# A change to a kernel

A Trainium2 kernel in Tile. Each change is traced through the code before it is run; then its result is given, and at the end why.

## The inputs

From the reference program:

~~~python
D_MODEL = 1024
BATCH = 1
SEQ = 256
DEPTH = 2
HEAD_DIM = 64
MLA_HEADS = 6
MLA_NOPE = 64
MLA_ROPE = 32
MLA_V = 64
MLA_QK = MLA_NOPE + MLA_ROPE
Q_LORA = 256
KV_LORA = 128
SWA_HEADS = 6
SWA_KV_HEADS = 2
SWA_GROUP = SWA_HEADS // SWA_KV_HEADS
WINDOW = 128
SB_HEADS = 4
BLOCK = 128
NUM_BUCKETS = 32
MAX_DISTANCE = 128
D_FF = 2816
ROPE_THETA = 10000.0
EPS = 1e-6
MLA_WIDTH = MLA_HEADS * MLA_V
SWA_WIDTH = SWA_HEADS * HEAD_DIM
SB_WIDTH = SB_HEADS * HEAD_DIM
D_MIX = MLA_WIDTH + SWA_WIDTH + SB_WIDTH
IN_SIZES = (Q_LORA, KV_LORA, MLA_ROPE,
            SWA_HEADS * HEAD_DIM, SWA_KV_HEADS * HEAD_DIM, SWA_KV_HEADS * HEAD_DIM,
            3 * SB_HEADS * HEAD_DIM)
D_IN = Q_LORA + KV_LORA + MLA_ROPE + (SWA_HEADS + 2 * SWA_KV_HEADS) * HEAD_DIM + 3 * SB_HEADS * HEAD_DIM
kernel_name = "hybrid_mla_swa_stickbreak_macaron"
_drawn_inputs = setup_inputs
def setup_inputs(seed: int = 0) -> dict:
    key = jax.random.key(seed)
    ks = jax.random.split(key, 24)
    f32 = jnp.float32
    def nrm(k, shape, scale):
        return jax.random.normal(k, shape, f32) * scale
    def gain(k, shape):
        return 1.0 + 0.1 * jax.random.normal(k, shape, f32)
    x = jax.random.normal(ks[0], (BATCH, SEQ, D_MODEL), f32)
    c = jax.random.normal(ks[1], (BATCH, D_MODEL), f32)
    offset = jax.random.randint(ks[2], (BATCH, 1), 0, 4096, dtype=jnp.int32)
    positions = offset + jnp.arange(SEQ, dtype=jnp.int32)[None, :]
    return {
        "x": x,
        "c": c,
        "positions": positions,
        "rel_bias": nrm(ks[3], (NUM_BUCKETS, SWA_HEADS), 0.5),
        "norm_g": gain(ks[4], (DEPTH, 3, D_MODEL)),
        "w_mod": nrm(ks[5], (DEPTH, D_MODEL, 9 * D_MODEL), 0.5 * D_MODEL ** -0.5),
        "b_mod": nrm(ks[6], (DEPTH, 9 * D_MODEL), 0.02),
        "w_ffn1_gu": nrm(ks[7], (DEPTH, D_MODEL, 2 * D_FF), D_MODEL ** -0.5),
        "w_ffn1_down": nrm(ks[8], (DEPTH, D_FF, D_MODEL), D_FF ** -0.5),
        "w_in": nrm(ks[9], (DEPTH, D_MODEL, D_IN), D_MODEL ** -0.5),
        "q_a_norm": gain(ks[10], (DEPTH, Q_LORA)),
        "kv_a_norm": gain(ks[11], (DEPTH, KV_LORA)),
        "w_uq": nrm(ks[12], (DEPTH, Q_LORA, MLA_HEADS * MLA_QK), Q_LORA ** -0.5),
        "w_ukv": nrm(ks[13], (DEPTH, KV_LORA, MLA_HEADS * (MLA_NOPE + MLA_V)), KV_LORA ** -0.5),
        "mla_q_norm": gain(ks[14], (DEPTH, MLA_QK)),
        "mla_k_norm": gain(ks[15], (DEPTH, MLA_QK)),
        "swa_q_norm": gain(ks[16], (DEPTH, HEAD_DIM)),
        "swa_k_norm": gain(ks[17], (DEPTH, HEAD_DIM)),
        "sinks": nrm(ks[18], (DEPTH, SWA_HEADS), 0.5),
        "out_norm": gain(ks[19], (DEPTH, D_MIX)),
        "w_out": nrm(ks[20], (DEPTH, D_MIX, D_MODEL), D_MIX ** -0.5),
        "w_ffn2_gu": nrm(ks[21], (DEPTH, D_MODEL, 2 * D_FF), D_MODEL ** -0.5),
        "w_ffn2_down": nrm(ks[22], (DEPTH, D_FF, D_MODEL), D_FF ** -0.5),
    }
def setup_inputs(seed=0):
    import zlib
    import numpy as np
    out = dict(_drawn_inputs(seed))
    spreads = {}
    factors = {'q_a_norm': 5.026,
     'mla_q_norm': 5.45,
     'mla_k_norm': 5.632,
     'swa_q_norm': 4.911,
     'swa_k_norm': 5.381,
     'sinks': 34.649}
    for name, (base, spread) in spreads.items():
        noise = np.random.default_rng([zlib.crc32(name.encode()), seed]).standard_normal(out[name].shape)
        drawn = base * np.exp(spread * noise) if base else spread * noise
        out[name] = __import__('jax').numpy.asarray(drawn.astype(out[name].dtype))
    for name, factor in factors.items():
        out[name] = (out[name] * factor).astype(out[name].dtype)
    return out
~~~

## The kernel

This version passes the check below. Parts that the changes do not touch are left out, as marked.

~~~python
from contextlib import ExitStack
import concourse.bass as bass
import concourse.tile as tile
from concourse import mybir
from concourse._compat import with_exitstack
F32 = mybir.dt.float32
F32R = mybir.dt.float32r
BF16 = mybir.dt.bfloat16
I32 = mybir.dt.int32
U8 = mybir.dt.uint8
AF = mybir.ActivationFunctionType
ALU = mybir.AluOpType
AX = mybir.AxisListType
P = 128
T = 256
D = 1024
KD = 8
DFF = 2816
NFF = DFF // P
EPS = 1e-6
NEG = -1e30
DEPTH = 2
NCOL = 251
C = {'RM': 0.7, 'RT': 0.45, 'RR': 0.35, 'R3': 0.8, 'R4': 0.5, 'R5': 0.2, 'NG': 8, 'NP': 4, 'X0': 2, 'TU': (0, 0), 'EARLY': (5, 7, 6), 'NRAW': 4, 'NHL': 5, 'L': [{'order': (2, 5, 3, 0, 4, 1), 'w': (3, 1, 1, 2, 1, 1), 's': (1, 1, 3, 1, 1, 1), 'mla': (4, 3, 0, 2, 1), 'swa': (3, 0, 1, 2), 'dense': 'kqv', 'pre': 1, 'on': {'p1': '', 'p0': '_d', 9472: '', 7424: 'dd', 0: '_d', 3328: 'd', 11520: 'd'}, 'U': (0, 4), 'PU': 1}, {'order': (0, 4, 5, 3, 1, 2), 'w': (2, 1, 1, 2, 1, 1), 's': (1, 1, 4, 1, 1, 1), 'mla': (4, 1, 3, 0, 2), 'swa': (2, 1, 0, 3), 'dense': 'kqv', 'pre': 8, 'on': {11520: 'd_d_', 'p0': 'dddd', 'p1': '_d', 7424: 'dddd', 9472: '_d', 0: ''}, 'U': (0, 4), 'PU': 0}]}
RM, RT, RR, R3, R4, R5, EARLY, NRAW, NHL = (C[k] for k in "RM RT RR R3 R4 R5 EARLY NRAW NHL".split())
NG = C['NG']
NP, X0 = C['NP'], C['X0']
XR, XH = 2, 0
INV2PI = 0.15915494309189535
FREQS = [1.0, 0.56234133, 0.31622776, 0.17782794, 0.1, 0.056234132, 0.031622775, 0.017782794,
         0.01, 0.0056234132, 0.0031622776, 0.0017782794, 0.001, 0.0005623413, 0.00031622776, 0.00017782794]
BUCKET_START = [1, 2, 3, 4, 5, 6, 7, 8, 9, 10, 11, 12, 13, 14, 15, 16, 19, 21, 24, 27, 31, 35, 40, 46, 52, 59, 67, 77,
                87, 99, 113]
def two_pi_parts():
    from fractions import Fraction
    import math
    v = Fraction("6.283185307179586476925286766559005768394338798750211641949889")
    out = []
    for _ in range(5):
        e = math.floor(math.log2(float(v)))
        q = Fraction(2) ** (e - 11)
        c = (v // q) * q
        out.append(float(c))
        v -= c
    return out
@with_exitstack
def trunk_kernel(ctx: ExitStack, tc: tile.TileContext, x, c, posc, positions, cols_in, row, w_mod, w_gu1, w_down1, w_in,
# ... lines 48 to 50 left out
    ACT, DVE, POOL, PE, SP = nc.scalar, nc.vector, nc.gpsimd, nc.tensor, nc.sync
    const = ctx.enter_context(tc.tile_pool(name="const", bufs=1))
    res = ctx.enter_context(tc.tile_pool(name="res", bufs=1))
    raw_p = ctx.enter_context(tc.tile_pool(name="raw", bufs=NRAW))
    hl_p = ctx.enter_context(tc.tile_pool(name="hl", bufs=NHL))
    wk = ctx.enter_context(tc.tile_pool(name="wk", bufs=2))
    g_p = ctx.enter_context(tc.tile_pool(name="g", bufs=3))
    dram = ctx.enter_context(tc.tile_pool(name="dram", bufs=1, space=bass.MemoryType.DRAM))
    ps = ctx.enter_context(tc.tile_pool(name="ps", bufs=4, space=bass.MemoryType.PSUM))
    def pmm():
        return ps.tile([P, 512], F32, tag="mm", name="mm")
    def pacc():
        return ps.tile([P, 512], F32, tag="acc", name="acc")
    xT = res.tile([P, KD, T], F32, name="xT")
    xa = res.tile([P, KD, T], F32, name="xa")
    h_hi = res.tile([P, KD, T + 2], F32R, name="h_hi")
    h_lo = res.tile([P, KD, T + 2], F32R, name="h_lo")
    hh, hl = h_hi[:, :, 0:T], h_lo[:, :, 0:T]
    sums = [None]
    bias = const.tile([P, 2, P, 6], F32, name="bias")
    crow = bias[0:1].rearrange("p b k h -> p (b k h)")[:, 0:D]
    ACT.dma_start(crow, c)
    for i in range(4):
        SP.dma_start(xT[:, 2 * i:2 * i + 2], x[:, 2 * i:2 * i + 2])
    cols = const.tile([P, NCOL], F32, name="cols")
# ... lines 76 to 88 left out
    ones = const.tile([P, P], F32, name="ones")
    POOL.memset(ones, 1.0)
    nhalf = const.tile([P, 16], F32, name="nhalf")
    POOL.memset(nhalf, -0.5)
    def triangle(name, dt, inside, outside, op, swap=False):
        t = const.tile([P, P], dt, name=name)
        sign = -1 if swap else 1
        POOL.memset(t, inside)
        POOL.affine_select(out=t, in_=t, compare_op=op, fill=outside, base=0, pattern=[[-sign, P]],
                           channel_multiplier=sign)
        return t
    ident = triangle("ident", F32, 1.0, 0.0, ALU.is_equal)
    cond = const.tile([P, D], F32, name="cond")
    for i in range(2):
        cp = ps.tile([P, 512], F32, tag="acc", name="cp")
        PE.matmul(cp, ones[0:1, :], crow[:, i * 512:(i + 1) * 512], start=True, stop=True)
        ACT.activation(cond[:, i * 512:(i + 1) * 512], cp, AF.Silu)
    eps = const.tile([P, 1], F32, name="eps")
    POOL.memset(eps, EPS)
    sel2 = const.tile([P, 2], F32, name="sel2")
# ... lines 109 to 111 left out
    nones = const.tile([P, P], F32, name="nones")
    POOL.memset(nones, -1.0)
    ntri = triangle("ntri", F32, -1.0, 0.0, ALU.is_ge)
    triT = triangle("triT", F32, 1.0, 0.0, ALU.is_ge, True)
    ntriT = triangle("ntriT", F32, 1.0, 0.0, ALU.is_gt)
    ident_b = const.tile([P, P], BF16, name="ident_b")
    POOL.tensor_copy(ident_b, ident)
    mq_b = triangle("mq_b", BF16, 0.0, NEG, ALU.is_ge)
    mk_b = triangle("mk_b", BF16, 0.0, NEG, ALU.is_gt, True)
    kgq = const.tile([P, P], U8, name="kgq")
    POOL.tensor_scalar(kgq, ntriT, 0.5, None, op0=ALU.is_gt)
    mq = triangle("mq", F32, 0.0, NEG, ALU.is_ge)
    gtm = const.tile([P, P], U8, name="gtm")
    POOL.tensor_scalar(gtm, ntri, -0.5, None, op0=ALU.is_gt)
    poc = const.tile([P, 2], I32, name="poc")
    rowb = const.tile([P, 140], F32, name="rowb")
    ropeg = rowb[:, 0:128].rearrange("p (l a d) -> p l a d", l=2, a=2)
    sink = rowb[:, 128:140].rearrange("p (l h) -> p l h", l=2)
    def smalls():
        SP.dma_start(poc, posc)
        SP.dma_start(rowb, row[:, 0:140].partition_broadcast(P))
        yield
    modc = const.tile([P, 2, 9, 8], F32, name="modc")
    def mod_finish(l, v, n, d):
# ... lines 136 to 139 left out
        for i in range(v, v + n):
# ... lines 141 to 145 left out
            elif i in (2, 8):
                DVE.tensor_scalar(m, m, 0.5, None, op0=ALU.mult)
    def mod_tile(l, v, d, w):
        return DVE.tensor_tensor_reduce(w, w, cond, 1.0, 0.0, ALU.mult, ALU.add, modc[:, l, v, d:d + 1])
    def mod_load(l, v, d, nv, nd):
        m = chunk("raw", F32, 2 * D).rearrange("p (a k) -> p a k", a=2)
        src = w_mod[l].rearrange("(v d p) k -> p v d k", d=KD, p=P)
        SP.dma_start(m, src[:, v, d:d + 2] if nv == 1 else src[:, v:v + 2, d])
        return m
    def mod_vec(l, v, order=True):
        for d in range(0, KD, 2):
            m = mod_load(l, v, d, 1, 2)
            yield
            for i in range(2):
                t = mod_tile(l, v, d + i, m[:, i])
                if order:
                    pin(t)
            if d == KD - 2:
                mod_finish(l, v, 1, slice(0, KD))
    more = {}
    turn = {"raw": 0, "hi": 0, "lo": 0}
    def chunk(tag, dt, n):
        pool, bufs = {"raw": (raw_p, NRAW)}.get(tag, (hl_p, NHL))
        if more:
            extra, m = more[tag]
            turn[tag] = (turn[tag] + 1) % (bufs + m)
            if turn[tag] >= bufs:
                pool = extra
            if pool is extra:
                return pool.tile([P, n], dt, tag=tag, bufs=m, name=tag)
        return pool.tile([P, n], dt, tag=tag, name=tag)
    def load(src, shape):
        n = shape[0] * shape[1] * shape[2]
        raw = chunk("raw", F32, 2048)[:, 0:n]
        if len(src.shape) == 3:
            SP.dma_start(raw.rearrange("p (a b) -> p a b", a=src.shape[1]), src)
        else:
            SP.dma_start(raw, src)
        return raw, raw.rearrange("p (a b c) -> p a b c", b=shape[1], c=shape[2])
    def unit(src, shape, on=""):
        return parts(load(src, shape)[0], shape, on)
    def parts(raw, shape, on=""):
# ... lines 188 to 202 left out
        return his, los
    def mm3(o, wh, wl, ah, al, start, stop, order=False):
        t = PE.matmul(o, wh, ah, start=start, stop=False)
        if order:
            pin(t)
        PE.matmul(o, wh, al, start=False, stop=False)
        PE.matmul(o, wl, ah, start=False, stop=stop)
    def token_scale(sq, bank, first=False):
        return spread_scale(rms(sq, bank, first), bank)
    def rms(sq, bank, first=False):
        sp = bank()
        for i, s in enumerate(sq):
            for b in range(2):
                t = PE.matmul(sp[:, b:b + 1], s[:, b * P:(b + 1) * P], ones[:, 0:1], start=i == 0 and b == 0,
                              stop=i == len(sq) - 1 and b == 1)
                if b == 0 and not first:
                    pin(t)
        v = wk.tile([P, 2], F32, tag="nv", name="nv")
        if first:
            ACT.activation(v, sp[:, 0:2], AF.Identity, scale=1.0 / D, bias=eps)
        else:
            DVE.tensor_scalar(v, sp[:, 0:2], 1.0 / D, EPS, op0=ALU.mult, op1=ALU.add)
        r = wk.tile([P, 2], F32, tag="nr", name="nr")
        POOL.tensor_tensor(r, v, nhalf[:, 0:2], op=ALU.pow)
        return r
    def spread_scale(r, bank):
        rb = bank()
        for b in range(2):
            t = PE.matmul(rb[:, b * P:(b + 1) * P], r[:, b:b + 1].to_broadcast([P, P]), ident, start=True, stop=True)
            if b == 0:
                pin(t)
        return rb[:, 0:T]
    def shifts(l, n):
        sh = modc[:, l, 3 * n]
        ACT.activation(h_hi[:, :, T], sh, AF.Copy)
        DVE.tensor_tensor(h_lo[:, :, T], sh, h_hi[:, :, T].bitcast(F32), op=ALU.subtract)
        ACT.activation(h_hi[:, :, T + 1], sh, AF.Copy)
        DVE.tensor_tensor(h_lo[:, :, T + 1], sh, h_hi[:, :, T + 1].bitcast(F32), op=ALU.subtract)
    def norm(l, n, rb):
        for d in range(KD):
            t = xa[:, d]
            sh = modc[:, l, 3 * n, d:d + 1]
            DVE.tensor_tensor(t, t, rb, op=ALU.mult)
            ACT.activation(hh[:, d], t, AF.Identity, bias=sh)
            DVE.scalar_tensor_tensor(hl[:, d], t, sh, hh[:, d].bitcast(F32), op0=ALU.add, op1=ALU.subtract)
    def residual(l, v, pair, psum, nxt):
# ... lines 249 to 256 left out
        sq = wk.tile([P, 2, T], F32, tag="sq", name="sq")
# ... lines 258 to 272 left out
    def slot(acc, d):
        i = d % 2 if d < 7 or len(acc) == 4 else 0
        return acc[4 if d == 7 and len(acc) > 4 else d // 2][:, i * T:(i + 1) * T]
    def down(acc, w, acts, first):
        for i, (ah, al) in enumerate(acts):
            for d in range(KD):
                cs = slice(d * P, (d + 1) * P)
                mm3(slot(acc, d), w[0][i][:, cs], w[1][i][:, cs], ah, al,
                    first and i == 0 and (d % 2 == 0 or len(acc) > 4 and d == 7), False)
                if d % 4 == 3:
                    yield
    def down_last(acc, src, acts, l, v, nxt, behind=()):
        for u in range(2):
            with ExitStack() as es:
                for ins in behind:
                    es.enter_context(tc.issue_after(ins))
                w = unit(src[u], (4, 1, 512))
            ds = range(4 * u, 4 * u + 4)
            order = [(d, i) for i in range(3) for d in ds] + [(d, 3) for d in ds] if u == 0 else \
                [(d, i) for d in ds for i in range(4)]
            for d, i in order:
                cs = slice((d % 4) * P, (d % 4 + 1) * P)
                alone = len(acc) > 4 and d >= 6
                mm3(slot(acc, d), w[0][i][:, cs], w[1][i][:, cs], *acts[i], False, (d % 2 == 1 or alone) and i == 3)
                if i == 3 and alone:
                    DVE.scalar_tensor_tensor(xT[:, d], slot(acc, d), modc[:, l, v, d:d + 1], xT[:, d], op0=ALU.mult,
                                             op1=ALU.add)
                    SP.dma_start(out[:, d:d + 1], xT[:, d:d + 1])
                elif i == 3 and d % 2:
                    residual(l, v, d // 2, acc[d // 2], nxt)
    def ffn(l, n, wgu, wd, nxt, tick):
# ... lines 304 to 307 left out
        gt = {}
        behind = [None, None]
        def up_unscaled(f0):
            banks = [[bank() for _ in range(2)] for bank in (pmm, pacc)]
            for u in range(2):
                w = unit(wgu[f0 // 2, u].rearrange("p k c -> p (k c)"), (4, 2, 2 * P))
                for t in range(2):
                    for k in range(4):
                        kk = u * 4 + k
                        cs = slice(t * P, (t + 1) * P)
                        for a in range(2):
                            mm3(banks[t][a][:, 0:T + 2], w[0][k][:, a, cs], w[1][k][:, a, cs], h_hi[:, kk], h_lo[:, kk],
                                kk == 0, kk == 7, k == 0 and a == 0 and (t or u))
                    if u == 0 and t == 1:
                        r = rms([sums[0][:, 0]], pacc)
                    if u == 1 and t == 0:
                        rb = spread_scale(r, pacc)
                        rsb = wk.tile([P, T], F32, tag="rsb", bufs=1, name="rsb")
                        ACT.activation(rsb, rb, AF.Copy)
            norm(l, n, rsb)
            gt[f0 // 2] = g_p.tile([P, 2, 2, T], F32R, tag="g0", name="g")
            for t in range(2):
                g = gt[f0 // 2][:, t]
                sc = wk.tile([P, 2], F32, tag="shc", name="shc")
                for a in range(2):
                    ACT.activation(sc[:, a:a + 1], banks[t][a][:, T:T + 1], AF.Copy)
                sg = wk.tile([P, T], F32, tag="sg", name="sg")
                DVE.tensor_tensor(sg, banks[t][0][:, 0:T], rsb, op=ALU.mult)
                ACT.activation(sg, sg, AF.Silu, bias=sc[:, 0:1])
                gg = wk.tile([P, T], F32, tag="gg", name="gg")
                DVE.tensor_tensor(gg, banks[t][1][:, 0:T], rsb, op=ALU.mult)
                DVE.scalar_tensor_tensor(gg, gg, sc[:, 1:2], sg, op0=ALU.add, op1=ALU.mult)
                ACT.activation(g[:, 0], gg, AF.Copy)
                DVE.tensor_tensor(g[:, 1], gg, g[:, 0].bitcast(F32), op=ALU.subtract)
        def up_first():
            banks = [pacc() if t < 4 else pmm() for t in range(NG)]
            ms = [m0]
            for k in range(KD):
                raw, view = load(wgu[0:NG // 2, k // 4, :, k % 4].rearrange("j p c -> p j c"), (NG, 1, 2 * P))
                if k + 1 < KD:
                    ms.append(mod_load(0, 0, k + 1, 2, 1))
                opening(k, ms[k])
                w = parts(raw[:, 0:(NG - NP) * 2 * P], (NG - NP, 1, 2 * P))
                for t in range(NG):
                    cs = slice((t % 2) * P, (t % 2 + 1) * P)
                    for a in range(2):
                        i = (t // 2) * 2 + a
                        o, first, last = banks[t][:, a * T:(a + 1) * T], k == 0 and a == 0, k == 7 and a == 1
                        if t < NG - NP:
                            mm3(o, w[0][i][:, cs], w[1][i][:, cs], hh[:, k], hl[:, k], first, last)
# ... lines 358 to 373 left out
        def up(f0, G):
# ... lines 375 to 377 left out
            for t in list(range(4, G)) + list(range(min(G, 4))):
                f = f0 + t
                if f % 2 == 0:
                    gt[f // 2] = (more["g"] if t >= 4 else g_p).tile([P, 2, 2, T], F32R, tag="g%d" % max(t - 3, 0), name="g")
                g = gt[f // 2][:, f % 2]
                sg = wk.tile([P, T], F32, tag="sg", name="sg")
                ACT.activation(sg, banks[t][:, 0:T], AF.Silu)
                gg = wk.tile([P, T], F32, tag="gg", name="gg")
                DVE.tensor_tensor(gg, sg, banks[t][:, T:2 * T], op=ALU.mult)
                behind[0] = ACT.activation(g[:, 0], gg, AF.Copy).ins
                behind[1] = DVE.tensor_tensor(g[:, 1], gg, g[:, 0].bitcast(F32), op=ALU.subtract).ins
        def opening(d, m):
            if d:
                DVE.tensor_tensor(xa[:, d], xT[:, d], rb0, op=ALU.mult)
                for i in range(2):
                    mod_tile(0, i, d, m[:, i])
                mod_finish(0, 0, 2, slice(d, d + 1))
                ACT.activation(xa[:, d], xa[:, d], AF.Identity, scale=modc[:, 0, 1, d:d + 1], bias=modc[:, 0, 0, d:d + 1])
            ACT.activation(hh[:, d], xa[:, d], AF.Copy)
            DVE.tensor_tensor(hl[:, d], xa[:, d], hh[:, d].bitcast(F32), op=ALU.subtract)
        acc = []
        def acts(j):
            g = gt.pop(j)
            return [(g[:, i, 0], g[:, i, 1]) for i in range(2)]
        def dn():
            j = min(gt)
            if not acc:
                acc.extend(pacc() for _ in range(4))
                if nxt is None:
                    acc.append(pmm())
            drain(down(acc, unit(wd[j], (2, 1, D)), acts(j), j == 0))
            tick()
# ... lines 410 to 417 left out
            f0 += G
        down_last(acc, wd[NFF // 2 - 2:], acts(NFF // 2 - 2) + acts(NFF // 2 - 1), l, 3 * n + 2, nxt, behind)
    ropet = const.tile([P, 2, 2, 2, 64], F32, name="ropet")
    def rope_tables(rp):
        n = [P, 2, 16]
        yield
        pf = rp.tile([P, 2], F32, name="pf")
        DVE.tensor_copy(pf, poc)
        ang = rp.tile(n, F32, name="ang")
        for b in range(2):
            POOL.tensor_scalar(ang[:, b], freqs, pf[:, b:b + 1], None, op0=ALU.mult)
        kf = rp.tile(n, F32, name="kf")
        ki = rp.tile(n, I32, name="ki")
        ka = rp.tile(n, F32, name="ka")
        kb = rp.tile(n, F32, name="kb")
        kt = rp.tile(n, F32, name="kt")
        r = rp.tile(n, F32, name="rr")
        yield
        pin(DVE.tensor_scalar(kf, ang, INV2PI, None, op0=ALU.mult))
        DVE.tensor_copy(ki, kf)
        DVE.tensor_copy(kf, ki)
        DVE.tensor_scalar(ka.bitcast(I32), kf.bitcast(I32), -4096, None, op0=ALU.bitwise_and)
        POOL.tensor_tensor(kb, kf, ka, op=ALU.subtract)
        src = ang
        for cc in two_pi_parts():
            for kk in (ka, kb):
                POOL.tensor_scalar(kt, kk, -cc, None, op0=ALU.mult)
                POOL.tensor_tensor(r, kt, src, op=ALU.add)
                src = r
        yield
        pin(DVE.tensor_scalar(kf, r, INV2PI, None, op0=ALU.mult))
        DVE.tensor_copy(ki, kf)
        DVE.tensor_copy(kf, ki)
        for cc in two_pi_parts()[:4]:
            POOL.tensor_scalar(kt, kf, -cc, None, op0=ALU.mult)
            POOL.tensor_tensor(r, kt, r, op=ALU.add)
        yield
        PI = 3.1415925
        POOL.tensor_scalar(r, r, PI, -PI, op0=ALU.min, op1=ALU.max)
        cs = rp.tile([P, 2, 3, 16], F32, name="cs")
        ar = rp.tile(n, F32, name="ar")
        pin(DVE.scalar_tensor_tensor(ar, r, -1.0, r, op0=ALU.mult, op1=ALU.max))
        POOL.tensor_scalar(ar, ar, -1.0, 1.5707963267948966, op0=ALU.mult, op1=ALU.add)
        yield
        pin(ACT.activation(cs[:, :, 0], ar, AF.Sin))
        pin(ACT.activation(cs[:, :, 1], r, AF.Sin))
        POOL.tensor_scalar(cs[:, :, 2], cs[:, :, 1], -1.0, None, op0=ALU.mult)
        yield
        for l in range(DEPTH):
            for b in range(2):
                def trig(i):
                    return cs[:, b, i].rearrange("p (o d) -> p o d", o=1).to_broadcast([P, 2, 16])
                o = ropet[:, l, :, b]
                g1, g2 = ropeg[:, l, :, 0:16], ropeg[:, l, :, 16:32]
                POOL.tensor_tensor(o[:, :, 0:16], trig(0), g1, op=ALU.mult)
                POOL.tensor_tensor(o[:, :, 16:32], trig(0), g2, op=ALU.mult)
                POOL.tensor_tensor(o[:, :, 32:48], trig(2), g2, op=ALU.mult)
                POOL.tensor_tensor(o[:, :, 48:64], trig(1), g1, op=ALU.mult)
        yield
    def bias_table(bp):
        posi = bp.tile([P, T], I32, name="posi")
        SP.dma_start(posi, positions.partition_broadcast(P))
        step = bp.tile([P, 6], F32, name="step")
        rest = bp.tile([P, 6], F32, name="rest")
        part = bp.tile([P, 6], BF16, name="part")
        steps = bp.tile([P, 3, 4, 6], BF16, name="steps")
# ... lines 484 to 491 left out
        ph = bp.tile([P, 2, T], F32, name="ph")
        pc = bp.tile([P, 2, 2], F32, name="pc")
        ti = bp.tile([P, T], I32, name="ti")
        tj = bp.tile([P, 2], I32, name="tj")
        for i, (op, sh) in enumerate(((ALU.arith_shift_right, 16), (ALU.bitwise_and, 65535))):
            DVE.tensor_scalar(ti, posi, sh, None, op0=op)
            DVE.tensor_copy(ph[:, i], ti)
            DVE.tensor_scalar(tj, poc, sh, None, op0=op)
            DVE.tensor_copy(pc[:, i], tj)
        yield
        rel = bp.tile([P, 3, P], F32, name="rel")
        rl = bp.tile([P, 3, P], F32, name="rl")
        for i, (qb, kb) in enumerate(((0, 0), (1, 1), (1, 0))):
            qs = slice(qb * P, (qb + 1) * P)
            DVE.tensor_scalar(rel[:, i], ph[:, 0, qs], pc[:, 0, kb:kb + 1], 65536.0, op0=ALU.subtract, op1=ALU.mult)
            DVE.tensor_scalar(rl[:, i], ph[:, 1, qs], pc[:, 1, kb:kb + 1], None, op0=ALU.subtract)
        DVE.tensor_tensor(rel, rel, rl, op=ALU.add)
        DVE.copy_predicated(rel[:, 1], kgq, rel[:, 2])
        relc = bp.tile([P, 2, P], BF16, name="relc")
        DVE.tensor_scalar(relc, rel[:, 0:2], 0.0, 127.0, op0=ALU.max, op1=ALU.min)
        yield
        relm = dram.tile([P, 2 * P], BF16, name="relm")
# ... lines 514 to 516 left out
        for i in range(2):
            t = bp.tile([P, 16, 2, P], BF16, tag="far", bufs=2, name="far")
# ... lines 519 to 524 left out
        for i in range(4):
            if i % 2 == 0:
                hot = bp.tile([P, 16, 2, P], BF16, tag="hot", name="hot")
# ... lines 528 to 541 left out
    def weave(chains):
        live = [[] for _ in chains]
        while any(c[0] for c in chains) or any(live):
            for (queue, width, steps), v in zip(chains, live):
                if queue and len(v) < width:
                    v.append(queue.pop(0))
                for g in list(v):
                    for _ in range(steps):
                        if next(g, 0) == 0:
                            v.remove(g)
                            break
    def drain(it):
        while True:
            try:
                next(it)
            except StopIteration as e:
                return e.value
    def attention(l, ap, aw, bg):
        def step(n):
            for _ in range(n):
                next(bg, None)
        wi = w_in[l]
        o_nat = xa.rearrange("p k t -> p (k t)").rearrange("p (b d) -> p b d", b=2)
        gss = ap.tile([P, 2, 3], F32, name="gss")
        gv = ap.tile([P, 2, 3], F32, name="gv")
        gr = ap.tile([P, 2, 3], F32, name="gr")
        def heads3(a):
            return a.rearrange("p (h d) -> p h d", h=3)
        def spread(a, n):
            return a.rearrange("p (h o) -> p h o", o=1).to_broadcast([P, a.shape[-1], n])
        def over_heads(a, n):
            return a.rearrange("p (o d) -> p o d", o=1).to_broadcast([P, n, a.shape[-1]])
        def natural(c0, n, nu, bank=pacc):
            if 2 * n <= 512:
                one = bank()
                banks = [one[:, 0:n], one[:, n:2 * n]]
            else:
                banks = [bank()[:, 0:n] for _ in range(2)]
            shared = 2 * n <= 512
            step = KD // nu
            for u in range(nu):
                wh, wl = unit(wi[:, c0 + u * step * n:c0 + (u + 1) * step * n], (step, 1, n), C["L"][l]["on"].get(c0, ""))
                for k in range(step):
                    for b in range(2):
                        kk = u * step + k
                        ts = slice(b * P, (b + 1) * P)
                        mm3(banks[b], hh[:, kk, ts], hl[:, kk, ts], wh[k], wl[k],
                            kk == 0 and not (shared and b), kk == 7 and not (shared and not b))
                    if k % 2:
                        yield
            return banks
        def unscaled(c0, widths, banks, nu=2):
            n = sum(widths)
            step = KD // nu
            for u in range(nu):
                wh, wl = unit(wi[:, c0 + u * step * n:c0 + (u + 1) * step * n], (step, 1, n), C["L"][l]["on"].get(c0, "")[2*u:])
                for k in range(step):
                    kk = u * step + k
                    for i, m in enumerate(widths):
                        cs = slice(i * P, i * P + m)
                        mm3(banks[i][0:m, 0:T + 2], wh[k][:, cs], wl[k][:, cs], h_hi[:, kk], h_lo[:, kk], kk == 0, kk == 7,
                            C["L"][l]["PU"] and k == 0 and i == 0)
                yield
        def transposed(c0, n):
            banks = [pacc() for _ in range((n + 1) // 2)]
            outs = [banks[i // 2][:, (i % 2) * T:(i % 2 + 1) * T] for i in range(n)]
            for u in range(2):
                wh, wl = unit(wi[:, c0 + u * 4 * n * P:c0 + (u + 1) * 4 * n * P], (4, 1, n * P), C["L"][l]["on"].get(c0, "")[2*u:])
                for k0 in (0, 2):
                    for i in range(n):
                        for k in range(k0, k0 + 2):
                            kk = u * 4 + k
                            cs = slice(i * P, (i + 1) * P)
                            mm3(outs[i], wh[k][:, cs], wl[k][:, cs], hh[:, kk], hl[:, kk], kk == 0 and i % 2 == 0,
                                kk == 7 and (i % 2 == 1 or i == n - 1))
                    yield
            return outs
        def group_norm(gi, a, z):
            for b in range(2):
                jk = aw.tile([P, 384], F32, tag="pr", name="junk")
# ... lines 622 to 624 left out
            for b in range(2):
                DVE.tensor_scalar(o_nat[:, b, a:z], o_nat[:, b, a:z], gr[:, b, gi:gi + 1], None, op0=ALU.mult)
            yield
            for d in range(a // P, z // P):
# ... lines 629 to 642 left out
        rsb = wk.tile([P, T], F32, tag="rsb", bufs=1, name="rsb")
        ACT.activation(rsb, rb, AF.Copy)
        cqk = ap.tile([P, 4, T], F32, name="cqk")
        banks = {}
        def stick_in(i, at):
            if C["L"][l]["U"][i] == at:
                banks[i] = [pacc(), pacc()]
                drain(unscaled(3328 + 2048 * i, (P, P), banks[i], 1))
                left = banks.copy()
                for j in left if len(left) == 2 else ():
                    stick_out(j)
                if len(outs) == 4:
                    norm(l, 1, rsb)
        outs = set()
        def stick_out(j):
            for h in range(2):
                i = 2 * j + h
                outs.add(i)
                sc = wk.tile([P, 2], F32, tag="shc", name="shc")
                ACT.activation(sc, banks[j][h][:, T:T + 2], AF.Copy, scale=0.125 if i < 2 else 1.0)
                t = wk.tile([P, T], F32, tag="sg", name="ct")
                DVE.tensor_tensor(t, banks[j][h][:, 0:T], rsb, op=ALU.mult)
                ACT.activation(cqk[:, i], t, AF.Identity, scale=0.125 if i < 2 else 1.0, bias=sc[:, 0:1])
            banks.pop(j)
        stick_in(0, 0)
        stick_in(1, 0)
        small = raw_p.tile([P, 2048], F32, tag="raw", name="small")[:, 0:1920]
# ... lines 670 to 672 left out
        lsh = ap.tile([P, 4], F32, name="lsh")
        lt = ap.tile([P, 3, T], F32, tag="s5", name="lt")
        lsq = ap.tile([P, 3, T], F32, tag="s3", name="lsq")
        cT = ap.tile([P, 3, T], F32, tag="s4", name="cT")
        kpT = ap.tile([32, T], F32, name="kpT")
# ... lines 678 to 704 left out
        kpe = ap.tile([P, 2, 32], F32, name="kpe")
        ACT.activation(kpe.rearrange("p b d -> p (b d)"), ls[:, 8:72], AF.Copy)
        lv = ap.tile([P, 2, 2], F32, name="lv")
        DVE.tensor_scalar(lv[:, 0], ls[:, 0:2], 1.0 / 256, EPS, op0=ALU.mult, op1=ALU.add)
        DVE.tensor_scalar(lv[:, 1], ls[:, 2:4], 1.0 / 128, EPS, op0=ALU.mult, op1=ALU.add)
        lr = ap.tile([P, 2, 2], F32, name="lr")
        POOL.tensor_tensor(lr, lv, nhalf[:, 0:4].rearrange("p (a b) -> p a b", a=2), op=ALU.pow)
        lr2 = ap.tile([P, 2, 2], F32, name="lr2")
        DVE.scalar_tensor_tensor(lr2, lr, 1.0 / 96, lr, op0=ALU.mult, op1=ALU.mult)
        kpss = ap.tile([P, 2], F32, name="kpss")
        for b in range(2):
            jk = aw.tile([P, 32], F32, tag="jk", name="junk")
            ACT.activation(jk, kpe[:, b], AF.Square, accum_out=kpss[:, b:b + 1])
        DVE.tensor_scalar(kpss, kpss, 1.0 / 96, EPS, op0=ALU.mult, op1=ALU.add)
        qcat = ap.tile([P, 1536], F32, tag="s1", name="qcat")[:, 0:1152].rearrange("p (b h d) -> p b h d", b=2, h=6)
        kcat = ap.tile([P, 1536], F32, tag="s2", name="kcat")[:, 0:1152].rearrange("p (b h d) -> p b h d", b=2, h=6)
        va = ap.tile([P, 2, 6, 64], F32, name="va")
        qss = ap.tile([P, 2, 6], F32, name="qss")
        kss = ap.tile([P, 2, 6], F32, name="kss")
        ksq = ap.tile([P, 2, 6, 64], F32, tag="s5", name="ksq")
        def rope(dst, src, tb, n, nm):
            ta = aw.tile([P, n, 32], F32, tag="ropa" + nm, name="ropa")
            t2 = aw.tile([P, n, 32], F32, tag="ropb" + nm, name="ropb")
            DVE.tensor_tensor(ta, src, over_heads(tb[:, 0:32], n), op=ALU.mult)
            DVE.tensor_tensor(t2[:, :, 0:16], src[:, :, 16:32], over_heads(tb[:, 32:48], n), op=ALU.mult)
            DVE.tensor_tensor(t2[:, :, 16:32], src[:, :, 0:16], over_heads(tb[:, 48:64], n), op=ALU.mult)
            DVE.tensor_tensor(dst, ta, t2, op=ALU.add)
        kv = ap.tile([P, 2, 6], F32, name="kv")
# ... lines 733 to 738 left out
        rk = ap.tile([P, 2, 6], F32, name="rk")
        POOL.tensor_tensor(rk.rearrange("p b h -> p (b h)"), kv.rearrange("p b h -> p (b h)"), nhalf[:, 0:12], op=ALU.pow)
        for b in range(2):
            krs.append(aw.tile([P, 1, 32], F32, tag="kr", name="kr"))
# ... lines 743 to 749 left out
        for b in range(2):
            for hf in range(2):
# ... lines 752 to 759 left out
                sq = aw.tile([P, 3, 96], F32, tag="pr", name="qsq")
# ... lines 761 to 764 left out
        rkn = ap.tile([P, 2, 6], F32, name="rkn")
# ... lines 766 to 772 left out
        qv = ap.tile([P, 2, 6], F32, name="qv")
        for b in range(2):
            DVE.tensor_scalar(qv[:, b], qss[:, b], lr2[:, 0, b:b + 1], EPS, op0=ALU.mult, op1=ALU.add)
        rq = ap.tile([P, 2, 6], F32, name="rq")
# ... lines 777 to 779 left out
        gq = ap.tile([P, 1], F32, name="gq")
        DVE.memset(gq, 1.0)
        DVE.tensor_tensor(gq[0:64], c_mq[0:64, l:l + 1], c_mk[0:64, l:l + 1], op=ALU.mult)
        qT = ap.tile([96, 6, T], F32, name="qT")
        kT = ap.tile([96, 6, T], F32, name="kT")
# ... lines 785 to 798 left out
        vc = ap.tile([P, 2, T], F32, name="vc")
        done = set()
        def values():
            cv = yield from natural(7424, 256, 1)
            for b in range(2):
                ACT.activation(vc[:, b], cv[b], AF.Copy)
            done.add("v")
            yield
        def after(need, it):
            while not need <= done:
                yield
            yield from it
        def mark(it, name):
            yield from it
            done.add(name)
        def stick():
            tiles = [(par, k0, T - k0) for k0 in (P, 0) for par in range(2)]
            starts = (0, 256, 512, 1024)
            zz = ap.tile([P, 1536], F32, tag="s1", name="zz")
            sp = ap.tile([P, 1536], F32, tag="s2", name="spt")
            def scores(z, par, k0, n, closed):
                rr = slice(par * 64, (par + 1) * 64)
                for i in range(2):
                    PE.matmul(z[:, i * n:(i + 1) * n], cqk[rr, 2 + i, k0:k0 + P], cqk[rr, i, k0:T], start=i == 0,
                              stop=False)
                for i in range(2):
                    PE.matmul(z[:, i * n:i * n + P], ident_b, mk_b, start=False, stop=closed and i == 1)
# ... lines 826 to 865 left out
        vs = ap.tile([P, 2, P], F32, name="vs")
        ksT = ap.tile([P, T], F32, name="ksT")
        rqs = ap.tile([P, 2, 2, 3], F32, name="rqs")
        rqs6 = rqs.rearrange("p b s i -> p b (s i)")
        win = {}
        def swa_keys():
            ksv = yield from natural(9472, 256, 1)
            kn = aw.tile([P, 2, P], F32, tag="pU", name="kn")
            kss2 = ap.tile([P, 2, 2], F32, name="kss2")
            for b in range(2):
                for h in range(2):
                    jk = aw.tile([P, 64], F32, tag="jk", name="junk")
                    ACT.activation(jk, ksv[b][:, h * 64:(h + 1) * 64], AF.Square, accum_out=kss2[:, b, h:h + 1])
                ACT.activation(vs[:, b], ksv[b][:, P:2 * P], AF.Copy)
            kv2 = ap.tile([P, 4], F32, name="kv2")
            DVE.tensor_scalar(kv2, kss2.rearrange("p b h -> p (b h)"), 1.0 / 64, EPS, op0=ALU.mult, op1=ALU.add)
            rk2 = ap.tile([P, 4], F32, name="rk2")
# ... lines 883 to 893 left out
        def swa_queries():
            qps = yield from transposed(11520, 3)
            qsT = win["q"] = ap.tile([P, 3, T], F32, tag="s4", name="qsT")
            gs = ap.tile([P, 1], F32, name="gs")
            DVE.tensor_tensor(gs, c_sq[:, l:l + 1], c_sk[:, l:l + 1], op=ALU.mult)
            sqs = ap.tile([P, 3, T], F32, tag="s3", name="sqs")
# ... lines 900 to 908 left out
            rv = ap.tile([P, 2, 2, 3], F32, name="rv")
# ... lines 910 to 916 left out
        rs = ap.tile([P, 2, 6], F32, name="rs")
        nm = ap.tile([P, 2, 6], F32, name="nm")
        mx = ap.tile([P, 2, 6], F32, name="mx")
        sm = ap.tile([P, 2, 6], F32, name="sm")
        def mla_group(b, h0, ph):
# ... lines 922 to 932 left out
            pr = aw.tile([P, 512], F32, tag="pr", name="pr")
# ... lines 934 to 943 left out
            pT = aw.tile([P, 512], F32, tag="pT", name="pT")
# ... lines 945 to 955 left out
        smx = ap.tile([P, 2, 6], F32, name="smx")
        snm = ap.tile([P, 2, 6], F32, name="snm")
        ssm = ap.tile([P, 2, 6], F32, name="ssm")
        esk = ap.tile([P, 2, 6], F32, name="esk")
        srs = ap.tile([P, 2, 6], F32, name="srs")
        def swa_group(b, s):
            rr = slice(s * 64, (s + 1) * 64)
            hs = slice(s * 3, s * 3 + 3)
            sb = aw.tile([P, 3, P], F32, tag="sb", name="sb")
            for kb in ((b - 1, b) if b else (b,)):
# ... lines 966 to 970 left out
                if kb != b:
                    sc = dst = aw.tile([P, 3, P], F32, tag="pU", name="sc")
# ... lines 973 to 983 left out
            pr = aw.tile([P, 512], F32, tag="pr", name="pr")
# ... lines 985 to 996 left out
            pT = aw.tile([P, 512], F32, tag="pT", name="pT")
            pT3 = pT[:, 0:384].rearrange("p (i k) -> p i k", i=3)
            if b:
                DVE.tensor_tensor(pT3, tp3, over_heads(triT, 3), op=ALU.mult)
                pU = aw.tile([P, 3, P], F32, tag="pU", name="pU")
# ... lines 1002 to 1017 left out
        def project():
            mid = [ap.tile([P, 6, T], F32R, tag=t, name="mid") for t in ("s1", "s2")]
            for d in range(KD):
                mix[d] = (mid[0][:, d - 2], mid[1][:, d - 2]) if 2 <= d < 6 else (hh[:, d], hl[:, d])
            for n, (gi, a, z) in enumerate(((2, 768, 1024), (0, 0, 384))):
                while n and "mla" not in done:
                    yield
                yield from group_norm(gi, a, z)
                if n == 0:
                    acc.extend(pacc() for _ in range(4))
                w = unit(w_out[l, n], (2, 1, D), C["L"][l]["on"].get("p%d" % n, ""))
                yield from down(acc, w, [mix[6 - 6 * n + i] for i in range(2)], n == 0)
        acc = []
        left = [5]
        def count(it):
            yield from it
            left[0] -= 1
            if not left[0]:
                done.add("mla")
        mla = [count(g) for g in mla]
        swa = [after({"k", "q"}, g) for g in swa]
        L = C["L"][l]
# ... lines 1040 to 1045 left out
        down_last(acc, w_out[l, 2:4], [mix[d] for d in range(2, 6)], l, 5, (l, 2))
    def chain(*its):
        for it in its:
            for _ in it:
                yield
    def ticker(*tasks):
        due = [0.0] * len(tasks)
        def tick():
            for i, (it, n) in enumerate(tasks):
                due[i] += n
                while due[i] >= 1:
                    next(it, None)
                    due[i] -= 1
        return tick
# ... lines 1060 to 1075 left out
    rb0 = wk.tile([P, T], F32, tag="rsb", bufs=1, name="rsb")
    pin(ACT.activation(rb0, rb, AF.Copy))
    for l in range(DEPTH):
        if l == 0:
            with tc.tile_pool(name="bt", bufs=1) as bp:
                ms = chain(*(mod_vec(l, v) for v in (4, 3, 2)))
                later = chain(*(mod_vec(l, v, False) for v in (5, 7, 6)))
                ts = chain(smalls(), bias_table(bp))
                rs = rope_tables(bp)
                more.update({"raw": (bp, X0), "hi": (bp, 0), "lo": (bp, 0), "g": bp})
                ffn(l, 0, w_gu1[l], w_down1[l], (l, 1), ticker((chain(ms, later), RM), (ts, RT), (rs, RR)))
                drain(ms)
                drain(ts)
                drain(rs)
                more.clear()
        else:
# ... lines 1092 to 1098 left out
        else:
            drain(ms)
            ms = chain(*(mod_vec(l, v, False) for v in (5, 7, 6) if v not in EARLY))
        with tc.tile_pool(name="ap", bufs=1) as ap, tc.tile_pool(name="aw", bufs=2) as aw:
            attention(l, ap, aw, ms)
            drain(ms)
        ex = ExitStack()
        xp = ex.enter_context(tc.tile_pool(name="xp", bufs=1))
# ... lines 1107 to 1110 left out
        if l == 0:
            ms = chain(mod_vec(l, 8), *(mod_vec(l + 1, v) for v in (1, 0, 4, 3, 2) + EARLY))
        else:
            ms = mod_vec(l, 8)
        ffn(l, 2, w_gu2[l], w_down2[l], (l + 1, 0) if l == 0 else None, ticker((ms, (R3, R5)[l])))
        if l:
            more.clear()
            ex.close()
def _layout(np, a):
    f = {k: np.ascontiguousarray(v) for k, v in a.items()}
    def tiles(v):
        return v.reshape(-1, 128).T
    def pad(v, n):
        return np.concatenate([v, np.zeros((v.shape[0], n - v.shape[1]), v.dtype)], axis=1)
    def four(v):
        return np.concatenate([v, v, v, v])
    cols = np.concatenate([
        np.tile(np.array(FREQS, np.float32), (128, 1)), tiles(f["norm_g"]), tiles(f["out_norm"]), tiles(f["q_a_norm"]),
        tiles(f["kv_a_norm"]), tiles(f["b_mod"]), pad(f["mla_q_norm"], 128).T, pad(f["mla_k_norm"], 128).T,
        np.tile(f["swa_q_norm"], (1, 2)).T, np.tile(f["swa_k_norm"], (1, 2)).T, four(f["rel_bias"]),
# ... lines 1131 to 1134 left out
    def gu(w):
        return w.reshape(2, 2, 4, 128, 2, 11, 256).transpose(0, 5, 1, 3, 2, 4, 6).reshape(2, 11, 2, 128, 4, 512)
    def rows(w, order):
        w = w.reshape(2, -1, 128, 1024)[:, order]
        a, b = w[:, :-4], w[:, -4:]
        a = a.reshape(2, -1, 2, 128, 1024).transpose(0, 1, 3, 2, 4).reshape(2, -1, 128, 2048)
        b = b.reshape(2, 4, 128, 2, 512).transpose(0, 3, 2, 1, 4).reshape(2, 2, 128, 2048)
        return np.concatenate([a, b], axis=1)
    def piece(w):
        return w.reshape(2, -1, 128, w.shape[-1]).transpose(0, 2, 1, 3).reshape(2, 128, -1)
# ... lines 1145 to 1154 left out
def _unlay(np, o):
    return np.ascontiguousarray(o.transpose(2, 1, 0).reshape(1, 256, 1024))
def kernel(**inputs):
# ... lines 1158 to 1164 left out
    for i, a in enumerate(_layout(_np, inputs)):
        arrays[f"in_{i}_dram"] = a
        args.append(nc.dram_tensor(f"in_{i}_dram", a.shape, _mybir.dt.from_np(a.dtype), kind="ExternalInput").ap())
    args.append(nc.dram_tensor("out_dram", (128, 8, 256), F32, kind="ExternalOutput").ap())
# ... lines 1169 to 1173 left out
~~~

## The check

Each version is built for the chip and then run in the instruction-level simulator with its race detector on. The run must end, and the outputs must be finite and agree with the reference within bounds. A version can fail by a data race, a semaphore race, a deadlock, NaN or inf, wrong values, a read of memory that it has not written, or a refusal by the build. The simulator fills memory that was never written with NaN and refuses most reads of bytes that still belong to an earlier tile. Tile gives a tile its slot at its first write; tiles of one tag take their slots in the order in which the code first writes them, while other ready work may be reordered; a deadlock over slots is found when the kernel is built. The race detector takes semaphore waits and drains, with what follows from them, as order. Queue order serves between TensorE's matmuls and transposes, except in the row-tile case below; on another engine it does not order a compute instruction's write after an earlier compute instruction's read, whatever the distance. It also counts as data races, when nothing orders them, two engines on one PSUM bank and 32-partition quadrant, reads included; two matmuls from different row tiles of one tiling mode into one bank and quadrant; and two Pool instructions in which different Q7 cores both read or both write the same 16 partitions, the cores being counted from each operand's start partition. A wait on an engine's compute instruction covers its earlier compute instructions. Most reads of SBUF or PSUM bytes last written under another tensor's name are refused, padding included.

## Change 1, to the kernel above

~~~diff
--- before.py
+++ after.py
@@ -18,6 +18,7 @@
 DFF = 2816
 NFF = DFF // P
 EPS = 1e-6
+HROW = T + 16
 NEG = -1e30
 DEPTH = 2
 NCOL = 251
@@ -63,9 +64,10 @@
         return ps.tile([P, 512], F32, tag="acc", name="acc")
     xT = res.tile([P, KD, T], F32, name="xT")
     xa = res.tile([P, KD, T], F32, name="xa")
-    h_hi = res.tile([P, KD, T + 2], F32R, name="h_hi")
-    h_lo = res.tile([P, KD, T + 2], F32R, name="h_lo")
+    h_hi = res.tile([P, KD, HROW], F32R, name="h_hi")
+    h_lo = res.tile([P, KD, HROW], F32R, name="h_lo")
     hh, hl = h_hi[:, :, 0:T], h_lo[:, :, 0:T]
+    hhs, hls = h_hi[:, :, 0:T + 2], h_lo[:, :, 0:T + 2]
     sums = [None]
     bias = const.tile([P, 2, P, 6], F32, name="bias")
     crow = bias[0:1].rearrange("p b k h -> p (b k h)")[:, 0:D]
@@ -316,7 +318,7 @@
                         kk = u * 4 + k
                         cs = slice(t * P, (t + 1) * P)
                         for a in range(2):
-                            mm3(banks[t][a][:, 0:T + 2], w[0][k][:, a, cs], w[1][k][:, a, cs], h_hi[:, kk], h_lo[:, kk],
+                            mm3(banks[t][a][:, 0:T + 2], w[0][k][:, a, cs], w[1][k][:, a, cs], hhs[:, kk], hls[:, kk],
                                 kk == 0, kk == 7, k == 0 and a == 0 and (t or u))
                     if u == 0 and t == 1:
                         r = rms([sums[0][:, 0]], pacc)
@@ -599,7 +601,7 @@
                     kk = u * step + k
                     for i, m in enumerate(widths):
                         cs = slice(i * P, i * P + m)
-                        mm3(banks[i][0:m, 0:T + 2], wh[k][:, cs], wl[k][:, cs], h_hi[:, kk], h_lo[:, kk], kk == 0, kk == 7,
+                        mm3(banks[i][0:m, 0:T + 2], wh[k][:, cs], wl[k][:, cs], hhs[:, kk], hls[:, kk], kk == 0, kk == 7,
                             C["L"][l]["PU"] and k == 0 and i == 0)
                 yield
         def transposed(c0, n):
~~~

### Trace

1. Hunks in order.
 - Constant `HROW = T + 16`, which is 272.
 - `h_hi` and `h_lo` in pool `res` (bufs=1) go from row 258 to row 272. New views `hhs`, `hls` cover columns 0:258; `hh`, `hl` stay 0:256.
 - `up_unscaled`: the moving operands become `hhs[:, kk]`, `hls[:, kk]`, into `banks[t][a][:, 0:T + 2]`.
 - `unscaled`: the same replacement, into `banks[i][0:m, 0:T + 2]`.

2. Are the matmul shapes still equal? `hhs[:, kk]` is [128, 258] and the output has 258 columns, 1032 bytes of a 2048-byte bank. At kk=0 it starts at byte 0 of the tile, at kk=4 at 4352, at kk=7 at 7616. The last row is read to 7616+1032=8648, inside 8704. Dtype stays F32R, unit step, 4-byte aligned. The shapes agree.

3. Who writes the columns that are read? `norm` and `opening` write through `hh[:, d]` and `hl[:, d]`, columns 0 to 255. `shifts` writes `h_hi[:, :, T]`, `h_hi[:, :, T + 1]` and the two `h_lo` columns, so 256 and 257. Its step becomes 272 elements, below the 16-bit limit. Columns 258 to 271 stay NaN, and each changed matmul stops at 257. The writes that fill columns 0:T before the unscaled reads sit partly in `residual`, lines 249 to 272 left out; the view keeps the tile name and columns, so those writes keep their meaning. Unwritten padding is not reached from printed lines.

4. Does any other use take the full row? `natural`, `transposed` and `up_first` use `hh`/`hl`; `mix[d]` uses `hh[:, d], hl[:, d]`. Lines 358 to 373 and 678 to 704 are left out, and whether they name `h_hi[:, k]` cannot be read.

5. Order: the views belong to the same tiles, and no engine, start flag or bank changes. The WAR of `norm` (writing `hh`) after the 258-column matmuls overlaps columns 0:256 exactly as before. No instruction is added, so no new pairing of engines arises.

6. Space: growth is 14·4·8 = 448 bytes per tile, 896 per partition for both. Does the attention phase have that room? Bytes per partition, rounding each tile to 32:
 - `res` after: 8192+8192+8704+8704 = 33792.
 - `raw`: 4·8192 = 32768.
 - `hl_p`: `on` strings are sliced `[2*u:]`, two characters per unit, and `up_first` hands `parts` 4·256 = 1024 columns, so a hi or lo chunk appears to be 1024 F32R, 4096 bytes. Two tags of 5: 40960. The body of `parts` is left out.
 - `g0`: 3·4096 = 12288.
 - `wk`: sq 4096, sg 2048, gg 2048, rsb 1024, nv/nr/shc 192: 9408.
 - `const`: bias 6144, cols 1024, cond 4096, seven F32 [P,P] tiles (ones, ident, nones, ntri, triT, ntriT, mq) 3584, three bf16 768, two U8 256, rowb 576, modc 576, ropet 2048, nhalf/eps/sel2/poc 160: 19232.
 Persistent sum: 148448.

7. `ap`: s1 and s2 12288 (`mid` is [P, 6, T]), s3, s4, s5 9216, cqk 4096, qT and kT 12288, va 3072, vc 2048, vs 1024, ksT 1024, kpT 1024, kpe 256: 46336. Small ones: twenty 64-byte tiles or fewer plus the 32-byte ones, counted by name: eighteen of 48 bytes at 64 (qss, kss, kv, rk, rkn, qv, rq, rqs, rv, rs, nm, mx, sm, smx, snm, ssm, esk, srs) 1152; thirteen at 32 (gss, gv, gr, lsh, lv, lr, lr2, kpss, gq, kss2, kv2, rk2, gs) 416. `ap` is 47904.
 `aw`, bufs=2: pr 4096, pT 4096, sb 3072, pU 3072, jk 512, kr 256, and ropa/ropb under two `nm` suffixes with n=3 and n=1, (384+128)·2·2 = 2048. `aw` is 17152.

8. Total: 148448+47904+17152 = 213504. The Trainium skill, in its SBUF page, leaves 224 KiB less 16 KiB of DMA scratch, 208 KiB = 212992. The new total is 512 over; the old one, 212608, leaves 384. So the passing version fits and 896 more does not. Tiles in left-out lines could only raise both sums. Soft points are the chunk size and the `nm` suffixes: with one suffix the total drops by 512 and exactly touches the limit.

9. Could the phases avoid coexisting? `const`, `res`, `raw`, `hl`, `wk`, `g` are entered on `ctx` for the whole kernel, while `ap` and `aw` are open together in `with ... as ap, ... as aw`. The `bt` pool has closed by then, which helps nothing here.

10. Weighing: the riskiest new reads, `hhs`/`hls`, are closed by `shifts` filling columns T and T+1, so values and order should hold. The fault left is room, met at build before anything runs. The forecast is that the build refuses the attention pools for lack of SBUF, with doubt from the unseen body of `parts` and the exact limit.

Verdict before the run: the build refuses it (chance of passing: 24 in 100).

### Result

The version was refused by the build.

~~~text
ValueError: Not enough space for pool "aw" with 16.75 kb per partition, max_allocated=0 in MemoryType.SB. There was 16.09375 kb per partition left
  Pool allocated at kernel.py:1104
  line 1172, in kernel: trunk_kernel(tc, *args)
~~~

## Why change 1 failed

Another version passed the same check. Against the failing version:

~~~diff
--- before.py
+++ after.py
@@ -92,8 +92,8 @@
     POOL.memset(ones, 1.0)
     nhalf = const.tile([P, 16], F32, name="nhalf")
     POOL.memset(nhalf, -0.5)
-    def triangle(name, dt, inside, outside, op, swap=False):
-        t = const.tile([P, P], dt, name=name)
+    def triangle(name, dt, inside, outside, op, swap=False, pool=const):
+        t = pool.tile([P, P], dt, name=name)
         sign = -1 if swap else 1
         POOL.memset(t, inside)
         POOL.affine_select(out=t, in_=t, compare_op=op, fill=outside, base=0, pattern=[[-sign, P]],
@@ -120,16 +120,12 @@
     POOL.tensor_copy(ident_b, ident)
     mq_b = triangle("mq_b", BF16, 0.0, NEG, ALU.is_ge)
     mk_b = triangle("mk_b", BF16, 0.0, NEG, ALU.is_gt, True)
-    kgq = const.tile([P, P], U8, name="kgq")
-    POOL.tensor_scalar(kgq, ntriT, 0.5, None, op0=ALU.is_gt)
-    mq = triangle("mq", F32, 0.0, NEG, ALU.is_ge)
     gtm = const.tile([P, P], U8, name="gtm")
     POOL.tensor_scalar(gtm, ntri, -0.5, None, op0=ALU.is_gt)
-    poc = const.tile([P, 2], I32, name="poc")
     rowb = const.tile([P, 140], F32, name="rowb")
     ropeg = rowb[:, 0:128].rearrange("p (l a d) -> p l a d", l=2, a=2)
     sink = rowb[:, 128:140].rearrange("p (l h) -> p l h", l=2)
-    def smalls():
+    def smalls(poc):
         SP.dma_start(poc, posc)
         SP.dma_start(rowb, row[:, 0:140].partition_broadcast(P))
         yield
@@ -420,7 +416,7 @@
             f0 += G
         down_last(acc, wd[NFF // 2 - 2:], acts(NFF // 2 - 2) + acts(NFF // 2 - 1), l, 3 * n + 2, nxt, behind)
     ropet = const.tile([P, 2, 2, 2, 64], F32, name="ropet")
-    def rope_tables(rp):
+    def rope_tables(rp, poc):
         n = [P, 2, 16]
         yield
         pf = rp.tile([P, 2], F32, name="pf")
@@ -476,7 +472,10 @@
                 POOL.tensor_tensor(o[:, :, 32:48], trig(2), g2, op=ALU.mult)
                 POOL.tensor_tensor(o[:, :, 48:64], trig(1), g1, op=ALU.mult)
         yield
-    def bias_table(bp):
+    def bias_table(bp, poc):
+        kgq = bp.tile([P, P], U8, name="kgq")
+        POOL.tensor_scalar(kgq, ntriT, 0.5, None, op0=ALU.is_gt)
+        mq = triangle("mq", F32, 0.0, NEG, ALU.is_ge, pool=bp)
         posi = bp.tile([P, T], I32, name="posi")
         SP.dma_start(posi, positions.partition_broadcast(P))
         step = bp.tile([P, 6], F32, name="step")
@@ -1082,8 +1081,9 @@
             with tc.tile_pool(name="bt", bufs=1) as bp:
                 ms = chain(*(mod_vec(l, v) for v in (4, 3, 2)))
                 later = chain(*(mod_vec(l, v, False) for v in (5, 7, 6)))
-                ts = chain(smalls(), bias_table(bp))
-                rs = rope_tables(bp)
+                poc = bp.tile([P, 2], I32, name="poc")
+                ts = chain(smalls(poc), bias_table(bp, poc))
+                rs = rope_tables(bp, poc)
                 more.update({"raw": (bp, X0), "hi": (bp, 0), "lo": (bp, 0), "g": bp})
                 ffn(l, 0, w_gu1[l], w_down1[l], (l, 1), ticker((chain(ms, later), RM), (ts, RT), (rs, RR)))
                 drain(ms)
~~~

`h_hi` and `h_lo` in pool `res` take `HROW`, 272, in place of `T + 2`, 258. Each gains 14·4·8 = 448 bytes per partition, 896 together. `res` is entered on `ctx`, so it is still open when `ap` and `aw` are opened for attention. `aw` needs 16.75 kb, 17152 bytes; the message reports 16.09375 kb, 16480 bytes, left. The shortage is 672 bytes. Without the growth 17376 would have been left, so the passing kernel fitted with 224 bytes to spare, which protected the same `aw` line there. The deciding rule, that pools open together must fit one partition, comes from the message.

The repair takes `kgq` (128 bytes), `mq` (512) and `poc` (32, an 8-byte tile padded) out of `const`, which lives to the end, and puts them in `bp`, closed before `attention`. That frees 672 bytes, exactly the shortage. This cures the lack of room and leaves the wider rows in place; `pool=const` in `triangle` and the `poc` arguments only carry the move.

On a chip. The build refuses this version, so no program exists and nothing reaches a chip.

The trace in hindsight. Steps 6 to 8 decided it, by the right cause; `aw` at 17152 matches the message exactly. Step 8 is false in two numbers: "the new total is 512 over" should be 672, and the old one "leaves 384" should be 224. Both miss by 160 bytes. Its "exactly touches the limit" misses by the same 160: with one suffix the total would still have been 160 over. The additions recount correctly. Step 6 rested on a guess at the chunk size in `parts`. The result settles the second `nm` suffix for rope, since `aw` is 17152 with it and 16640 without, and the doubt about exactly touching the limit. The order and value findings of steps 2 to 5 were not run in this version.

To carry over. When tiles in a pool that stays open for the whole kernel are widened, add up in bytes every pool open in the fullest phase, here `ap` with `aw`, because 896 bytes can exceed the 224 that were spare.
